# A change to a kernel

A Trainium2 kernel in Tile. Each change is traced through the code before it is run; then its result is given, and at the end why.

## The inputs

From the reference program:

~~~python
D_MODEL = 2048
BATCH = 1
SEQ = 256
DEPTH = 1
ATTN_HEADS = 8
HEAD_DIM = 128
ATTN_WIDTH = ATTN_HEADS * HEAD_DIM
CONV_WIDTH = D_MODEL // 2
CONV_K = 3
MOBA_BLOCK = 256
MOBA_TOP_K = 3
QUERY_CHUNK = 64
D_FF = 4 * D_MODEL
PLE_DIM = 256
RMS_EPS = 1e-6
IN_SIZES = (ATTN_WIDTH, ATTN_WIDTH, ATTN_WIDTH, CONV_WIDTH, CONV_WIDTH, CONV_WIDTH, D_MODEL, D_MODEL)
IN_COLS = sum(IN_SIZES)
N_MIXERS = 2
N_META = 16
CONV_WIDTH_2 = 31
HEAD_DIM_2 = 64
N_HEADS = D_MODEL // HEAD_DIM_2
N_KV_HEADS = N_HEADS // 8
GROUP = N_HEADS // N_KV_HEADS
WINDOW = 128
BLOCK = 128
N_BUCKETS = 32
MAX_DISTANCE = 128
D_FF_2 = ((8 * D_MODEL + 3 * 256 - 1) // (3 * 256)) * 256
QKV_WIDTH = (N_HEADS + 2 * N_KV_HEADS) * HEAD_DIM_2
LN_EPS = 1e-5
NEG_INF = -1e30
_drawn_inputs = setup_inputs
def setup_inputs(seed=0):
    out = dict(first_inputs(seed))
    for name, value in second_inputs(seed + 1).items():
        if name != "x":
            out[name + "_2"] = value
    return out
def setup_inputs(seed=0):
    import zlib
    import numpy as np
    out = dict(_drawn_inputs(seed))
    spreads = {}
    factors = {'g_q': 8.0,
     'g_k': 8.0,
     'g_ple': 8.0,
     'conv_b_in_2': 4.461,
     'conv_b_dw_2': 2.784,
     'conv_ln_g_2': 4.317,
     'conv_ln_b_2': 4.998,
     'conv_b_out_2': 3.063,
     'norm_mix_pre_2': 4.579,
     'norm_mix_post_2': 5.173,
     'norm_ffn_pre_2': 4.368,
     'norm_ffn_post_2': 6.367}
    for name, (base, spread) in spreads.items():
        noise = np.random.default_rng([zlib.crc32(name.encode()), seed]).standard_normal(out[name].shape)
        drawn = base * np.exp(spread * noise) if base else spread * noise
        out[name] = jnp.asarray(drawn.astype(out[name].dtype))
    for name, factor in factors.items():
        out[name] = (out[name] * factor).astype(out[name].dtype)
    return out
~~~

## The kernel

This version passes the check below.

~~~python
from contextlib import ExitStack
import numpy as np
import concourse.bass as bass
import concourse.tile as tile
from concourse import mybir
from concourse.masks import make_identity
F32 = mybir.dt.float32
F32R = mybir.dt.float32r
BF16 = mybir.dt.bfloat16
AF = mybir.ActivationFunctionType
ALU = mybir.AluOpType
AX = mybir.AxisListType
PSUM = bass.MemoryType.PSUM
P = 128
S = 256
D = 2048
KT = D // P
C = 512
NC4 = D // C
META = 16
SM = S + META
NH = 8
FF1 = 8192
FF2 = 5632
RMS_EPS = 1e-6
LN_EPS = 1e-5
TAPS = 31
PAD = TAPS - 1 - META
BIG = 3.0e38
ROWS = {}
def _rows():
    at = 0
    for name, n in (
        ("g_mix", 16), ("g_mlp", 16), ("g_ple", 16), ("g_pre", 16), ("ln_g", 16), ("ln_b", 16),
        ("g_fpre", 16), ("b_in", 32), ("b_dw", 16), ("g_q", 1), ("g_k", 1), ("w_conv", 24),
        ("w_dw", TAPS * 16),
    ):
        ROWS[name] = at
        at += n
    return at
NROWS = _rows()
NTAB = -(-NROWS // P)
W_CG_CHUNKS = [8, 9, 10, 11, 6, 7, 12, 13, 14, 15, 16, 17, 18, 19]
FF2_GROUPS = [(0, 8), (8, 8), (16, 6)]
CW = 256
POOL_TAPS, POOL_TAPS_LAST, PE_TAPS_LAST, LATE_TAPS = 4, 7, 16, 8
class Act(list):
    def __init__(self, tiles):
        super().__init__(tiles)
        self.pending = []
        self.ahead = 2
    def need(self, k):
        while self.pending and self.pending[0][0] <= k + self.ahead:
            self.pending.pop(0)[1]()
class Kernel:
    RAW, HL, LEAD = 3, 5, 3
    def __init__(self, ctx, tc, a):
        self.tc, self.nc, self.a = tc, tc.nc, a
        pool = lambda name, bufs, **kw: ctx.enter_context(tc.tile_pool(name=name, bufs=bufs, **kw))
        self.const = pool("const", 1)
        self.rawp = pool("raw", self.RAW)
        self.hlp = pool("hl", self.HL)
        self.actp = pool("act", 4)
        self.m8p = pool("m8", 4)
        self.t2p = pool("t2", 4)
        self.smp = pool("sm", 2)
        self.accp = pool("acc", 4, space=PSUM)
        self.tpp = pool("tp", 2, space=PSUM)
        self.auxp = pool("aux", 2, space=PSUM)
        self.units = []
        self.n_loaded = self.n_split = self.n_taken = 0
        self.raws, self.parts, self.halves = {}, {}, []
        self.todo = []
        self.limit = 1 << 30
        self.lead = self.LEAD
        self.pool_lo = set()
    def plan(self, ap, half_units=2, pool_lo=False):
        u = len(self.units)
        self.units.append((ap, half_units))
        for i in range(half_units):
            if pool_lo:
                self.pool_lo.add(len(self.halves))
            self.halves.append((u, i))
    def plan_pair(self, ap0, ap1, pool_lo=(False, False)):
        at = len(self.halves)
        self.plan(ap0, pool_lo=pool_lo[0])
        self.plan(ap1, pool_lo=pool_lo[1])
        h, on = self.halves[at:], [at + i in self.pool_lo for i in range(4)]
        self.halves[at:] = [h[0], h[2], h[1], h[3]]
        self.pool_lo -= set(range(at, at + 4))
        self.pool_lo |= {at + i for i, j in enumerate((0, 2, 1, 3)) if on[j]}
    def load(self):
        u = self.n_loaded
        if u >= len(self.units):
            return
        ap, n = self.units[u]
        raw = self.rawp.tile([P, 2 * 1024], F32, name=f"raw{u}", tag="raw")
        self.raws[u] = raw
        self.nc.sync.dma_start(raw[:, :n * 1024], ap)
        self.n_loaded += 1
    def split(self):
        i = self.n_split
        if i >= len(self.halves):
            return
        u, j = self.halves[i]
        while self.n_loaded <= u:
            self.load()
        raw = self.raws[u][:, j * 1024:(j + 1) * 1024]
        hi = self.hlp.tile([P, 1024], F32R, name=f"hi{i}", tag="hi")
        lo = self.hlp.tile([P, 1024], F32R, name=f"lo{i}", tag="lo")
        self.nc.scalar.activation(hi, raw, AF.Copy)
        eng = self.nc.gpsimd if i in self.pool_lo else self.nc.vector
        eng.tensor_tensor(lo, raw, hi.bitcast(F32), op=ALU.subtract)
        self.parts[i] = (hi, lo)
        self.n_split += 1
        if self.n_split < len(self.halves):
            while self.n_loaded < min(len(self.units), min(u for u, _ in self.halves[self.n_split:self.n_split + 3]) + self.RAW):
                self.load()
    def take(self):
        i = self.n_taken
        while self.n_split <= min(i + self.lead, self.limit - 1, len(self.halves) - 1):
            self.split()
        self.n_taken += 1
        due = [f for n, f in self.todo if n <= i]
        self.todo = [(n, f) for n, f in self.todo if n > i]
        for f in due:
            f()
        return self.parts.pop(i)
    def fill(self):
        while self.n_split < min(self.n_taken + self.LEAD, len(self.halves)):
            self.split()
    def later(self, n, f):
        self.todo.append((self.n_taken + n - 1, f))
    def flush(self):
        while self.todo:
            todo, self.todo = self.todo, []
            for _, f in todo:
                f()
    def small(self, tag, n=8, bufs=None):
        return self.smp.tile([P, n], F32, name=tag, tag=tag, **({"bufs": bufs} if bufs else {}))
    def t2(self, name):
        return self.t2p.tile([P, C], F32, name=name, tag="t2")
    def rows(self, name, i, n=1):
        at = ROWS[name] + i
        return self.tab[:, at:at + n]
    def sumsq(self, x, out, parts=P):
        junk = self.smp.tile([P, C], BF16, name="junk", tag="junk", bufs=1)
        self.nc.scalar.activation(junk[:parts, :x.shape[-1]], x, AF.Square, accum_out=out)
    def rstd(self, sums, out, power=-0.5, count=D, eps=RMS_EPS):
        parts, n = out.shape[0], out.shape[1]
        v = self.small("rs_v")[:parts]
        if sums.shape[-1] > n:
            self.nc.vector.reduce_sum(v[:, :n], sums, axis=AX.X)
            sums = v[:, :n]
        self.nc.vector.tensor_scalar(v[:, :n], sums, 1.0 / count, eps, op0=ALU.mult, op1=ALU.add)
        e = self.mhalf if power == -0.5 else self.mone
        self.nc.gpsimd.tensor_tensor(out, v[:, :n], e[:parts, :n], op=ALU.pow)
    def new_act(self, name, halves=2):
        return Act([self.actp.tile([P, 8, 2, SM], F32R, name=f"{name}{i}", tag="act") for i in range(halves)])
    def put(self, act, kt, off, src, n=1, scale=None, width=S):
        t = act[kt // 8]
        k = kt % 8
        hi = t[:, k:k + n, 0, off:off + width]
        lo = t[:, k:k + n, 1, off:off + width]
        if n == 1:
            hi, lo = t[:, k, 0, off:off + width], t[:, k, 1, off:off + width]
        if scale is None:
            self.nc.scalar.activation(hi, src, AF.Copy)
            self.nc.vector.tensor_tensor(lo, src, hi.bitcast(F32), op=ALU.subtract)
        else:
            self.nc.scalar.activation(hi, src, AF.Copy, scale=scale)
            self.nc.vector.scalar_tensor_tensor(lo, src, scale, hi.bitcast(F32), op0=ALU.mult, op1=ALU.subtract)
    def turn(self, srcs, act, kt0, gain, off=0):
        tps = []
        for jj in range(2):
            tp = self.tpp.tile([P, 2, S], F32, name="tp", tag="tp")
            for j in range(2):
                for h in range(2):
                    k = 2 * jj + j
                    self.nc.tensor.transpose(tp[:, j, h * P:(h + 1) * P], srcs[h][:, k * P:(k + 1) * P], self.ident)
            tps.append(tp)
        for j in range(2):
            for jj in range(2):
                k = kt0 + 2 * jj + j
                self.put(act, k, off, tps[jj][:, j, :], scale=self.rows(gain, k))
    def acc(self, name="acc"):
        return [self.accp.tile([P, C], F32, name=f"{name}{h}", tag="acc") for h in range(2)]
    def gemm(self, act, k0, nk, *outs, last=True):
        mm = self.nc.tensor.matmul
        for kk in range(0, nk, 2):
            for out in outs:
                act.need(k0 + kk)
                hi, lo = self.take()
                for j in range(2):
                    k = k0 + kk + j
                    act.need(k)
                    t, kq = act[k // 8], k % 8
                    st, en = kk + j == 0, last and kk + j == nk - 1
                    w_hi, w_lo = hi[:, j * C:(j + 1) * C], lo[:, j * C:(j + 1) * C]
                    for h in range(2):
                        s = slice(h * P, (h + 1) * P)
                        mm(out[h], t[:, kq, 0, s], w_hi, start=st, stop=False)
                        mm(out[h], t[:, kq, 0, s], w_lo, start=False, stop=False)
                        mm(out[h], t[:, kq, 1, s], w_hi, start=False, stop=en)
    def gemm_t(self, act, nk, n=1):
        mm = self.nc.tensor.matmul
        outs = [[self.accp.tile([P, 2, S], F32, name=f"acct{b}", tag="acc") for b in range(2)] for _ in range(n)]
        for kk in range(0, nk, 4):
            for out in outs:
                act.need(kk)
                hi, lo = self.take()
                for j in range(4):
                    k = kk + j
                    act.need(k)
                    x = act[k // 8][:, k % 8, :, :S]
                    for b in range(2):
                        c = slice(j * CW + b * P, j * CW + (b + 1) * P)
                        if k == 0:
                            mm(out[b], hi[:, c], x, start=True, stop=False)
                            mm(out[b][:, 0], lo[:, c], x[:, 0], start=False, stop=False)
                        else:
                            mm(out[b][:, 0], lo[:, c], x[:, 0], start=False, stop=False)
                            mm(out[b], hi[:, c], x, start=False, stop=k == nk - 1)
        ts = []
        for out in outs:
            t = self.t2("gt").rearrange("p (b s) -> p b s", b=2)
            for b in range(2):
                self.nc.scalar.activation(t[:, b], out[b][:, 1], AF.Copy)
            for b in range(2):
                self.nc.vector.tensor_tensor(t[:, b], out[b][:, 0], t[:, b], op=ALU.add)
            ts.append(t)
        return ts if n > 1 else ts[0]
    def bcast(self, rows):
        out = self.auxp.tile([P, len(rows), S], F32, name="bc", tag="aux")
        n = len(rows)
        for h in range(2):
            dg = self.smp.tile([P, 384], F32, name="dg", tag="w", bufs=5)
            for i, r in enumerate(rows):
                self.nc.vector.tensor_scalar(dg[:, i * P:(i + 1) * P], self.ident, r[:, h:h + 1], None, op0=ALU.mult)
            self.nc.tensor.matmul(out[:, :, h * P:(h + 1) * P], self.ones,
                                  dg[:, :n * P].rearrange("p (a b) -> p a b", a=n), start=True, stop=True)
        return out
    def over2(self, row):
        return row.unsqueeze(1).to_broadcast([P, 2, S])
    def setup(self):
        nc, a = self.nc, self.a
        warm = self.small("warm")
        nc.gpsimd.memset(warm, 0.0)
        nc.scalar.activation(warm, warm, AF.Copy)
        self.res = self.const.tile([P, 2, D], F32, name="res")
        x = a["x"].rearrange("(h p) d -> p h d", p=P)
        self.tab = self.const.tile([P, NTAB * P], F32, name="tab")
        raw = self.m8p.tile([P, 2064], F32, name="tab_raw", tag="m8")
        full = NROWS // P
        nc.scalar.dma_start(raw[:, :P], a["table"][:P, :])
        for n in range(NC4):
            nc.sync.dma_start(self.res[:, :, n * C:(n + 1) * C], x[:, :, n * C:(n + 1) * C])
            u, i = divmod(n, 2)
            if i == 0:
                self.raws[u] = self.rawp.tile([P, 2 * 1024], F32, name=f"raw{u}", tag="raw")
                self.n_loaded += 1
            c = slice(i * 1024, (i + 1) * 1024)
            nc.sync.dma_start(self.raws[u][:, c], self.units[u][0][:, c])
        nc.scalar.dma_start(raw[:, P:full * P].rearrange("p (i c) -> p i c", c=P),
                            a["table"][P:full * P, :].rearrange("(i p) c -> p i c", p=P))
        n = NROWS - full * P
        if n:
            nc.scalar.dma_start(raw[:n, full * P:(full + 1) * P], a["table"][full * P:, :])
        self.tab_raw = raw
        self.load()
        self.ident = self.const.tile([P, P], F32, name="ident")
        make_identity(nc, self.ident)
        self.ones = self.const.tile([P, P], F32, name="ones")
        nc.gpsimd.memset(self.ones, 1.0)
        self.mhalf = self.const.tile([P, 8], F32, name="mhalf")
        nc.gpsimd.memset(self.mhalf, -0.5)
        self.mone = self.const.tile([P, 8], F32, name="mone")
        nc.gpsimd.memset(self.mone, -1.0)
        self.mask = self.const.tile([P, P], F32, name="mask")
        nc.gpsimd.memset(self.mask, BIG)
        nc.gpsimd.affine_select(self.mask, self.mask, pattern=[[-1, P]], compare_op=ALU.is_ge, fill=-BIG, base=0,
                                channel_multiplier=1)
    def table(self, first, last):
        nc = self.nc
        tp = self.auxp.tile([P, C], F32, name="tp", tag="aux")
        for i in range(first, last):
            n = min(P, NROWS - i * P)
            nc.tensor.transpose(tp[:, (i - first) * P:(i - first) * P + n], self.tab_raw[:n, i * P:(i + 1) * P],
                                self.ident[:n, :n])
        w = min(last * P, NROWS) - first * P
        nc.vector.tensor_copy(self.tab[:, first * P:first * P + w], tp[:, :w])
    def chunk(self, t, n):
        return [t[:, h, n * C:(n + 1) * C] for h in range(2)]
    def stats(self, n, tag="stat"):
        if n == 0:
            self.stat = self.smp.tile([P, 2, NC4], F32, name=tag, tag="stat")
        for h in range(2):
            self.sumsq(self.res[:, h, n * C:(n + 1) * C], self.stat[:, h, n:n + 1])
    def row_scale(self, name, power=-0.5):
        r = self.const.tile([P, 2], F32, name=name)
        self.rstd(self.stat, r, power)
        return r
    def project_in(self):
        nc = self.nc
        xT = self.new_act("xT")
        r1 = self.const.tile([P, 2], F32, name="r1")
        self.lead = 1
        self.table(0, 1)
        self.split()
        def part(n):
            self.turn(self.chunk(self.res, n), xT, 4 * n, "g_mix")
            if n == 0:
                for i in range(1, NTAB, 4):
                    self.later(2, lambda i=i: self.table(i, min(i + 4, NTAB)))
            self.later(2, lambda: self.stats(n))
            if n == NC4 - 1:
                self.later(2, lambda: self.rstd(self.stat, r1))
                self.lead = self.LEAD
        xT.pending = [(4 * n, lambda n=n: part(n)) for n in range(NC4)]
        qk = self.actp.tile([P, 2, NH, S], F32, name="qk", tag="act")
        for i in range(4):
            ps = self.acc()
            self.gemm(xT, 0, KT, ps)
            if i == 0:
                g = self.rows("g_q", 0)
                nc.vector.tensor_scalar(g, g, float(P) ** -0.5, None, op0=ALU.mult)
            self.qk_norm(ps, r1, qk[:, i // 2], 4 * (i % 2), "g_q" if i < 2 else "g_k")
        v = self.m8p.tile([P, 2, 1024], F32, name="v", tag="m8")
        for i in range(2):
            ps = self.acc()
            self.gemm(xT, 0, KT, ps)
            for h in range(2):
                nc.scalar.activation(v[:, h, i * C:(i + 1) * C], ps[h], AF.Copy, scale=r1[:, h:h + 1])
        self.oT = self.new_act("oT", 1)
        for h in range(NH):
            self.later(1 + 3 * h, lambda h=h: self.attend(h, qk, v))
        bc = self.bcast([r1])
        r1b = self.smp.tile([P, S], F32, name="r1b", tag="bc", bufs=2)
        nc.vector.tensor_copy(r1b, bc[:, 0])
        r1s = self.smp.tile([P, S], F32, name="r1s", tag="bc", bufs=2)
        nc.vector.tensor_tensor(r1s, r1b, r1b, op=ALU.mult)
        cc = self.m8p.tile([P, 8, S], F32, name="cc", tag="m8")
        for i in range(4):
            t = self.gemm_t(xT, KT)
            nc.vector.tensor_tensor(cc[:, 2 * i:2 * i + 2], t, self.over2(r1s), op=ALU.mult)
        uT = self.m8p.tile([P, 8, S + 2], F32, name="uT", tag="m8")
        nc.gpsimd.memset(uT[:, :, 0:2], 0.0)
        cv = self.m8p.tile([P, 8, S], F32, name="cv", tag="m8")
        for i in range(4):
            t = self.gemm_t(xT, KT)
            nc.vector.tensor_tensor(uT[:, 2 * i:2 * i + 2, 2:2 + S], t, cc[:, 2 * i:2 * i + 2], op=ALU.mult)
            for k in range(3):
                for c in range(2 * i, 2 * i + 2):
                    w = self.rows("w_conv", k * 8 + c)
                    if k == 0:
                        nc.vector.tensor_scalar(cv[:, c], uT[:, c, 0:S], w, None, op0=ALU.mult)
                    else:
                        nc.vector.scalar_tensor_tensor(cv[:, c], uT[:, c, k:k + S], w, cv[:, c],
                                                       op0=ALU.mult, op1=ALU.add)
            nc.vector.tensor_tensor(cv[:, 2 * i:2 * i + 2], cv[:, 2 * i:2 * i + 2], self.over2(r1b), op=ALU.mult)
        self.yT = self.new_act("yT", 1)
        for i in range(4):
            t = self.gemm_t(xT, KT)
            nc.vector.tensor_tensor(t, t, cv[:, 2 * i:2 * i + 2], op=ALU.mult)
            self.put(self.yT, 2 * i, 0, t, n=2)
        self.sig = []
        for g in range(2):
            ts = [self.m8p.tile([P, 8, S], F32, name=f"sig{g}{h}", tag="m8") for h in range(2)]
            self.sig.append(ts)
            for i in range(8):
                t = self.gemm_t(xT, KT)
                nc.vector.tensor_tensor(t, t, self.over2(r1b), op=ALU.mult)
                j = 2 * i % 8
                nc.scalar.activation(ts[i // 4][:, j:j + 2], t, AF.Sigmoid)
    def qk_norm(self, ps, r1, dst, head0, gain):
        nc = self.nc
        fs = []
        for h in range(2):
            f = self.t2("f")
            nc.scalar.activation(f, ps[h], AF.Copy, scale=r1[:, h:h + 1])
            ss = self.small("qk_ss")
            for j in range(4):
                self.sumsq(f[:, j * P:(j + 1) * P], ss[:, j:j + 1])
            rs = self.small("qk_rs")
            self.rstd(ss[:, 0:4], rs[:, 0:4], count=P)
            nc.vector.tensor_tensor(f.rearrange("p (a b) -> p a b", a=4), f.rearrange("p (a b) -> p a b", a=4),
                                    rs[:, 0:4].unsqueeze(2).to_broadcast([P, 4, P]), op=ALU.mult)
            fs.append(f)
        def go():
            for jj in range(2):
                tp = self.tpp.tile([P, 2, S], F32, name="tp", tag="tp")
                for j in range(2):
                    for h in range(2):
                        k = 2 * jj + j
                        nc.tensor.transpose(tp[:, j, h * P:(h + 1) * P], fs[h][:, k * P:(k + 1) * P], self.ident)
                nc.scalar.activation(dst[:, head0 + 2 * jj:head0 + 2 * jj + 2, :], tp, AF.Copy, scale=self.rows(gain, 0))
        self.later(3, go)
    def attend(self, hd, qk, v):
        nc = self.nc
        q, k = qk[:, 0, hd], qk[:, 1, hd]
        sc = self.auxp.tile([P, 384], F32, name="sc", tag="aux")
        nc.tensor.matmul(sc[:, 0:128], q[:, 0:128], k[:, 0:128], start=True, stop=True)
        nc.tensor.matmul(sc[:, 128:384], q[:, 128:256], k, start=True, stop=True)
        pr = self.smp.tile([P, 384], F32, name="pr", tag="w", bufs=5)
        st = self.small("at_st")
        nc.vector.tensor_tensor(pr[:, 0:128], sc[:, 0:128], self.mask, op=ALU.min)
        nc.vector.tensor_copy(pr[:, 128:256], sc[:, 128:256])
        nc.vector.tensor_tensor(pr[:, 256:384], sc[:, 256:384], self.mask, op=ALU.min)
        for b, s in enumerate((slice(0, 128), slice(128, 384))):
            nc.vector.reduce_max(st[:, b:b + 1], pr[:, s], axis=AX.X)
        nc.vector.tensor_scalar(st[:, 2:4], st[:, 0:2], -1.0, None, op0=ALU.mult)
        for b, s in enumerate((slice(0, 128), slice(128, 384))):
            nc.scalar.activation(pr[:, s], pr[:, s], AF.Exp, bias=st[:, 2 + b:3 + b], accum_out=st[:, 4 + b:5 + b])
        nc.vector.reciprocal(st[:, 6:8], st[:, 4:6])
        for b, s in enumerate((slice(0, 128), slice(128, 384))):
            nc.vector.tensor_scalar(pr[:, s], pr[:, s], st[:, 6 + b:7 + b], None, op0=ALU.mult)
        def turn():
            tp = self.auxp.tile([P, 384], F32, name="pt", tag="aux")
            for i in range(3):
                nc.tensor.transpose(tp[:, i * P:(i + 1) * P], pr[:, i * P:(i + 1) * P], self.ident)
            pt = self.smp.tile([P, 384], F32, name="ptT", tag="w", bufs=5)
            nc.scalar.activation(pt, tp, AF.Copy)
            def out():
                o = self.auxp.tile([P, S], F32, name="o", tag="aux")
                c = slice(hd * P, (hd + 1) * P)
                nc.tensor.matmul(o, v[:, 0, c], pt[:, 0:256], start=True, stop=False)
                nc.tensor.matmul(o[:, 128:256], v[:, 1, c], pt[:, 256:384], start=False, stop=True)
                self.put(self.oT, hd, 0, o)
            self.later(1, out)
        self.later(2, turn)
    def merge(self):
        nc = self.nc
        mT = self.new_act("mT")
        for i in range(8):
            j = 2 * i % 8
            t = self.gemm_t(self.oT, 8)
            nc.vector.tensor_tensor(t, t, self.sig[0][i // 4][:, j:j + 2], op=ALU.mult)
            y = self.gemm_t(self.yT, 8)
            nc.vector.tensor_tensor(y, y, self.sig[1][i // 4][:, j:j + 2], op=ALU.mult)
            nc.vector.tensor_tensor(t, t, y, op=ALU.add)
            self.put(mT, 2 * i, 0, t, n=2)
        rT = self.new_act("rT")
        for n in range(NC4):
            ps = self.acc()
            self.gemm(mT, 0, KT, ps)
            self.residual(n, ps)
            self.later(2, lambda n=n: self.turn(self.chunk(self.res, n), rT, 4 * n, "g_mlp"))
        return rT
    def residual(self, n, ps, scale=None, stats=True):
        for h in range(2):
            r = self.res[:, h, n * C:(n + 1) * C]
            if scale is None:
                self.nc.vector.tensor_tensor(r, ps[h], r, op=ALU.add)
            else:
                self.nc.vector.scalar_tensor_tensor(r, ps[h], scale[:, h:h + 1], r, op0=ALU.mult, op1=ALU.add)
        if stats:
            self.stats(n)
    def mlp(self, rT):
        nc = self.nc
        r2 = self.row_scale("r2", -1.0)
        groups = FF1 // D
        for g in range(groups):
            fT = self.new_act("fT")
            for i in range(8):
                t = self.gemm_t(rT, KT)
                nc.vector.scalar_tensor_tensor(t, t, 0.0, t, op0=ALU.max, op1=ALU.mult)
                self.put(fT, 2 * i, 0, t, n=2)
            if g == groups - 1:
                pT = self.new_act("pT")
            for n in range(NC4):
                ps = self.acc()
                self.gemm(fT, 0, KT, ps)
                self.residual(n, ps, r2, stats=g == groups - 1)
                if g == groups - 1:
                    self.later(2, lambda n=n: self.turn(self.chunk(self.res, n), pT, 4 * n, "g_ple"))
        return pT
    def embed(self, pT):
        nc = self.nc
        r3 = self.row_scale("r3")
        pe = self.pe
        for n in range(NC4):
            ps = self.acc()
            self.gemm(pT, 0, KT, ps)
            sg = []
            for h in range(2):
                t = self.t2("sg")
                nc.scalar.activation(t, ps[h], AF.Sigmoid, scale=r3[:, h:h + 1])
                sg.append(t)
            ps = self.acc()
            self.gemm(pe, 0, 2, ps)
            for h in range(2):
                nc.vector.tensor_tensor(sg[h], ps[h], sg[h], op=ALU.mult)
                r = self.res[:, h, n * C:(n + 1) * C]
                nc.vector.tensor_tensor(r, r, sg[h], op=ALU.add)
            self.stats(n)
        r4 = self.row_scale("r4")
        hT = self.new_act("hT")
        for q in range(2):
            self.put(hT, 8 * q, 0, self.meta[:, 8 * q * META:8 * (q + 1) * META], n=8, width=META)
        def part(n):
            hs = []
            for h in range(2):
                t = self.t2("hn")
                nc.vector.tensor_scalar(t, self.res[:, h, n * C:(n + 1) * C], r4[:, h:h + 1], None, op0=ALU.mult)
                hs.append(t)
            self.turn(hs, hT, 4 * n, "g_pre", off=META)
        hT.pending = [(4 * n, lambda n=n: part(n)) for n in range(NC4)]
        return hT
    def load_ple(self):
        nc = self.nc
        raw = self.m8p.tile([P, 2, 256], F32, name="p_raw", tag="m8")
        nc.gpsimd.dma_start(raw, self.a["p"].rearrange("(h p) d -> p h d", p=P))
        self.pe = Act([self.m8p.tile([P, 2, 2, S], F32R, name="pe", tag="m8")])
        def go():
            tp = self.tpp.tile([P, 2, S], F32, name="tp", tag="tp")
            for j in range(2):
                for h in range(2):
                    nc.tensor.transpose(tp[:, j, h * P:(h + 1) * P], raw[:, h, j * P:(j + 1) * P], self.ident)
            self.put(self.pe, 0, 0, tp, n=2)
        self.later(8, go)
    def load_meta(self):
        nc = self.nc
        raw = self.m8p.tile([P, 2064], F32, name="meta_raw", tag="m8")
        m = raw[:META, :D]
        nc.gpsimd.dma_start(m, self.a["meta"])
        self.meta = self.const.tile([P, KT * META], F32, name="meta")
        def go():
            st = self.small("meta_st")
            for n in range(NC4):
                self.sumsq(m[:, n * C:(n + 1) * C], st[:META, n:n + 1], META)
            r = self.small("meta_r")
            self.rstd(st[:META, 0:4], r[:META, 0:1])
            nc.vector.tensor_scalar(m, m, r[:META, 0:1], None, op0=ALU.mult)
            def turn():
                tp = self.tpp.tile([P, KT, META], F32, name="tp", tag="tp")
                for k in range(KT):
                    nc.tensor.transpose(tp[:, k, :], m[:, k * P:(k + 1) * P], self.ident[:META, :META])
                g = self.rows("g_pre", 0, KT).unsqueeze(2).to_broadcast([P, KT, META])
                nc.vector.tensor_tensor(self.meta.rearrange("p (k m) -> p k m", k=KT), tp, g, op=ALU.mult)
            self.later(3, turn)
        self.later(8, go)
    def conv_block(self, hT):
        nc = self.nc
        mm = nc.tensor.matmul
        vs = [self.m8p.tile([P, 8, S], F32, name=f"vs{h}", tag="m8") for h in range(2)]
        self.vs = vs
        self.bo = self.broadcast_row("b_out")
        self.gp = self.broadcast_row("g_post")
        self.bst = [self.const.tile([P, 8, 6], F32, name=f"bst{h}") for h in range(2)]
        diag = self.actp.tile([P, PE_TAPS_LAST, P], F32, name="diag", tag="act")
        for blks in [(b,) for b in range(KT)]:
            pas = [[self.accp.tile([P, C], F32, name="pa", tag="acc")[:, :SM] for _ in range(2)] for _ in blks]
            if blks[0] == KT - 1:
                self.limit = self.n_taken + 4
            for k0 in range(0, KT, 4):
                for pa in pas:
                    hT.need(k0)
                    hi, lo = self.take()
                    for j in range(4):
                        k = k0 + j
                        hT.need(k)
                        t, kq = hT[k // 8], k % 8
                        for g in range(2):
                            c = slice(j * CW + g * P, j * CW + (g + 1) * P)
                            mm(pa[g], hi[:, c], t[:, kq, 0, :], start=k == 0, stop=False)
                            mm(pa[g], hi[:, c], t[:, kq, 1, :], start=False, stop=False)
                            mm(pa[g], lo[:, c], t[:, kq, 0, :], start=False, stop=k == KT - 1)
                i = 4 * (blks[0] - 2) + k0 // 4
                if 0 <= i < PE_TAPS_LAST:
                    nc.scalar.activation(diag[:, i], self.ident, AF.Copy,
                                         scale=self.rows("w_dw", (TAPS - 1 - i) * 16 + KT - 1))
            for blk, pa in zip(blks, pas):
                self.taps(blk, pa, diag)
        self.limit = 1 << 30
        self.late()
        self.flush()
        return self.layer_norm()
    def taps(self, blk, pa, diag):
        nc = self.nc
        last = blk == KT - 1
        sg = self.t2("sg")[:, :SM]
        nc.scalar.activation(sg, pa[1], AF.Sigmoid, bias=self.rows("b_in", 16 + blk))
        u = self.smp.tile([P, 384], F32, name="u31", tag="w", bufs=5)
        nc.vector.memset(u[:, :PAD], 0.0)
        nc.vector.scalar_tensor_tensor(u[:, PAD:PAD + SM], pa[0], self.rows("b_in", blk), sg, op0=ALU.add, op1=ALU.mult)
        if blk < KT - 1:
            self.split()
        if blk:
            self.late()
        out = self.vs[blk // 8][:, blk % 8]
        w = lambda t: self.rows("w_dw", t * 16 + blk)
        x = lambda t: u[:, t:t + S]
        n_pool = POOL_TAPS_LAST if last else POOL_TAPS
        end = TAPS - (PE_TAPS_LAST if last else 0)
        two, prod = self.t2("two"), self.t2("prod")
        nc.scalar.activation(two[:, :S], x(0), AF.Identity, scale=w(0), bias=self.rows("b_dw", blk))
        nc.scalar.activation(two[:, S:], x(1), AF.Copy, scale=w(1))
        if last:
            ps = self.tpp.tile([P, S], F32, name="pt", tag="tp")
            for t in range(end, TAPS):
                nc.tensor.matmul(ps, diag[:, TAPS - 1 - t], x(t), start=t == end, stop=t == TAPS - 1)
        c = [prod[:, :S], prod[:, S:]]
        for n in range(n_pool):
            if n > 1:
                c.append(self.smp.tile([P, 384], F32, name="prod", tag="w", bufs=5)[:, :S])
            nc.scalar.activation(c[n], x(2 + n), AF.Copy, scale=w(2 + n))
            if last and n:
                nc.gpsimd.tensor_tensor(c[0], c[0], c[n], op=ALU.add)
        if not last:
            def sums():
                for n in range(1, n_pool):
                    nc.gpsimd.tensor_tensor(c[0], c[0], c[n], op=ALU.add)
            self.later(1, sums)
        cs = [self.auxp.tile([P, S], F32, name=f"cs{i}", tag="aux") for i in range(2)]
        acc = [two[:, :S], two[:, S:]]
        def run(t0, t1):
            for t in range(t0, t1):
                o = out if t == end - 1 else cs[t % 2]
                nc.vector.scalar_tensor_tensor(o, x(t), w(t), acc[t % 2], op0=ALU.mult, op1=ALU.add)
                acc[t % 2] = o
        def rest():
            run(mid, end)
            nc.vector.tensor_tensor(out, acc[end % 2], out, op=ALU.add)
            nc.vector.tensor_tensor(out, out, c[0], op=ALU.add)
            if last:
                nc.vector.tensor_tensor(out, ps, out, op=ALU.add)
        mid = end if last else end - LATE_TAPS
        run(2 + n_pool, mid)
        self.late = rest
        if blk % 2 == 0:
            return
        def go():
            tp = self.tpp.tile([P, 2, 2, P], F32, name="tp", tag="tp")
            for j in range(2):
                v = self.vs[blk // 8][:, blk % 8 - 1 + j]
                for h in range(2):
                    nc.tensor.transpose(tp[:, h, j], v[:, h * P:(h + 1) * P], self.ident)
            for h in range(2):
                nc.vector.bn_stats(self.bst[h][:, blk // 2], tp[:, h].rearrange("p a b -> p (a b)"))
        self.later(7, go)
    def layer_norm(self):
        nc = self.nc
        mv = self.const.tile([P, 2, 2], F32, name="mv")
        lr = self.const.tile([P, 2], F32, name="lr")
        for h in range(2):
            nc.vector.bn_aggr(mv[:, h, :], self.bst[h])
        bm = self.bcast([mv[:, :, 0]])
        self.rstd(mv[:, :, 1], lr, count=1, eps=LN_EPS)
        self.fill()
        br = self.bcast([lr])
        sT = self.new_act("sT")
        made = {}
        pair = lambda k: self.vs[k // 8][:, k % 8:k % 8 + 2]
        def center(k, op, by):
            if k < KT:
                nc.vector.tensor_tensor(pair(k), pair(k), self.over2(by[:, 0]), op=op)
        def gate(k):
            if k < KT:
                v = pair(k)
                sg = made[k] = self.t2("sg").rearrange("p (a b) -> p a b", a=2)
                for j in range(2):
                    g, b = self.rows("ln_g", k + j), self.rows("ln_b", k + j)
                    nc.scalar.activation(sg[:, j], v[:, j], AF.Sigmoid, scale=g, bias=b)
                    nc.vector.tensor_scalar(v[:, j], v[:, j], g, b, op0=ALU.mult, op1=ALU.add)
                center(k + 2, ALU.mult, br)
                nc.vector.tensor_tensor(sg, v, sg, op=ALU.mult)
        def part(k):
            self.put(sT, k, 0, made[k], n=2)
            gate(k + 2)
            center(k + 6, ALU.subtract, bm)
        for k in (0, 2, 4):
            center(k, ALU.subtract, bm)
        center(0, ALU.mult, br)
        gate(0)
        sT.ahead = 1
        sT.pending = [(k, lambda k=k: part(k)) for k in range(0, KT, 2)]
        return sT
    def broadcast_row(self, name):
        t = self.m8p.tile([P, 2064], F32, name=name, tag="m8")
        self.nc.gpsimd.dma_start(t[:, :D], self.a[name].to_broadcast([P, D]))
        return t
    def conv_out(self, sT):
        nc = self.nc
        bo, gp = self.bo, self.gp
        us = [self.m8p.tile([P, 2064], F32, name=f"u2{h}", tag="m8") for h in range(2)]
        st = self.smp.tile([P, 2, NC4], F32, name="stat", tag="stat")
        def gain(n):
            s = slice(n * C, (n + 1) * C)
            for h in range(2):
                nc.gpsimd.tensor_tensor(us[h][:, s], us[h][:, s], gp[:, s], op=ALU.mult)
        for ns in ((0, 1), (2,), (3,)):
            pss = [self.acc() for _ in ns]
            self.gemm(sT, 0, KT, *pss)
            for n, ps in zip(ns, pss):
                s = slice(n * C, (n + 1) * C)
                for h in range(2):
                    nc.vector.tensor_tensor(us[h][:, s], ps[h], bo[:, s], op=ALU.add)
                    self.sumsq(us[h][:, s], st[:, h, n:n + 1])
                if n < NC4 - 1:
                    gain(n)
        self.stat = st
        r5 = self.row_scale("r5")
        gain(NC4 - 1)
        gT = self.new_act("gT")
        def add(n):
            if n < NC4:
                s = slice(n * C, (n + 1) * C)
                for h in range(2):
                    r = self.res[:, h, s]
                    nc.vector.scalar_tensor_tensor(r, us[h][:, s], r5[:, h:h + 1], r, op0=ALU.mult, op1=ALU.add)
        def part(n):
            add(n + 1)
            self.turn(self.chunk(self.res, n), gT, 4 * n, "g_fpre")
            self.later(1, lambda: self.stats(n))
            if n == NC4 - 1:
                self.later(1, lambda: self.rstd(self.stat, self.r6))
                self.later(3, lambda: nc.vector.tensor_copy(self.r6b, self.bcast([self.r6])[:, 0]))
        self.r6 = self.const.tile([P, 2], F32, name="r6")
        self.r6b = self.smp.tile([P, S], F32, name="r6b", tag="bc", bufs=2)
        add(0)
        gT.pending = [(4 * n, lambda n=n: part(n)) for n in range(NC4)]
        return gT
    def swiglu(self, gT):
        nc = self.nc
        r6b = self.r6b
        ys = [self.m8p.tile([P, 2064], F32, name=f"ys{h}", tag="m8") for h in range(2)]
        gf = self.broadcast_row("g_fpost")
        st = self.smp.tile([P, 2, NC4], F32, name="stat", tag="stat")
        for gi, (c0, nch) in enumerate(FF2_GROUPS):
            fT = self.new_act("fT")
            for n in range(nch):
                if gi == n == 0:
                    z, u = self.gemm_t(gT, KT, 2)
                else:
                    z, u = self.gemm_t(gT, KT), None
                nc.vector.tensor_tensor(z, z, self.over2(r6b), op=ALU.mult)
                sg = self.t2("sg").rearrange("p (a b) -> p a b", a=2)
                nc.scalar.activation(sg, z, AF.Sigmoid)
                nc.vector.tensor_tensor(z, z, sg, op=ALU.mult)
                u = u or self.gemm_t(gT, KT)
                nc.vector.tensor_tensor(u, u, self.over2(r6b), op=ALU.mult)
                nc.vector.tensor_tensor(u, u, z, op=ALU.mult)
                self.put(fT, 2 * n, 0, u, n=2)
            end = gi == len(FF2_GROUPS) - 1
            for n in range(NC4):
                if end and n == NC4 - 1:
                    break
                s = slice(n * C, (n + 1) * C)
                ps = self.acc()
                self.gemm(fT, 0, 2 * nch, ps)
                for h in range(2):
                    if gi == 0:
                        nc.scalar.activation(ys[h][:, s], ps[h], AF.Copy)
                    else:
                        nc.vector.tensor_tensor(ys[h][:, s], ps[h], ys[h][:, s], op=ALU.add)
                    if end:
                        self.sumsq(ys[h][:, s], st[:, h, n:n + 1])
                        nc.gpsimd.tensor_tensor(ys[h][:, s], ys[h][:, s], gf[:, s], op=ALU.mult)
        self.stat = st
        self.finish(fT, 2 * nch, ys, gf, st)
    def finish(self, fT, nk, ys, gf, st):
        nc = self.nc
        n = NC4 - 1
        s = slice(n * C, (n + 1) * C)
        ps = self.acc()
        split = max(0, nk - 2 * self.HL)
        self.gemm(fT, 0, split, ps, last=False)
        parts = {k: self.take() for k in range(split, nk, 2)}
        r7 = self.const.tile([P, 2], F32, name="r7")
        for h in range(2):
            for k in range(split, nk):
                hi, lo = parts[k - k % 2]
                t, kq, c = fT[k // 8], k % 8, slice(k % 2 * C, (k % 2 + 1) * C)
                x = t[:, kq, :, h * P:(h + 1) * P]
                nc.tensor.matmul(ps[h], x[:, 0], hi[:, c], start=k == 0, stop=False)
                nc.tensor.matmul(ps[h], x[:, 0], lo[:, c], start=False, stop=False)
                nc.tensor.matmul(ps[h], x[:, 1], hi[:, c], start=False, stop=k == nk - 1)
            y, yg = ys[h][:, s], self.t2("yg")
            nc.vector.tensor_tensor(y, ps[h], y, op=ALU.add)
            self.sumsq(y, st[:, h, n:n + 1])
            nc.vector.tensor_tensor(yg, y, gf[:, s], op=ALU.mult)
            self.rstd(st[:, h:h + 1], r7[:, h:h + 1])
            out = self.a["out"][h * P:(h + 1) * P, :]
            for i in range(NC4):
                q = slice(i * C, (i + 1) * C)
                r, y = self.res[:, h, q], ys[h][:, q] if i < NC4 - 1 else yg
                if i < NC4 - 1:
                    nc.vector.scalar_tensor_tensor(r, y, r7[:, h:h + 1], r, op0=ALU.mult, op1=ALU.add)
                else:
                    nc.scalar.activation(y, y, AF.Copy, scale=r7[:, h:h + 1])
                    nc.gpsimd.tensor_tensor(r, y, r, op=ALU.add)
                nc.sync.dma_start(out[:, q], r)
    def schedule_stream(self):
        a = self.a
        for n in range(6):
            for k in range(4):
                self.plan(a["w_qkv"][n, k])
        for n in range(28):
            for k in range(2):
                self.plan(a["w_cg"][n, k])
        for n in range(8):
            self.plan(a["w_attn_out"][n, 0])
            self.plan(a["w_conv_out"][n, 0])
        for n in range(NC4):
            for k in range(4):
                self.plan(a["w_o"][n, k])
        for g in range(FF1 // D):
            for n in range(8):
                for k in range(2):
                    self.plan(a["w_up"][8 * g + n, k])
            for n in range(NC4):
                for k in range(4):
                    self.plan(a["w_down"][n, 4 * g + k])
        for n in range(NC4):
            for k in range(4):
                self.plan(a["w_gate"][n, k])
            self.plan(a["w_proj"][n, 0], 1)
        for n in range(KT):
            for k in range(2):
                self.plan(a["c_in"][n, k], pool_lo=True)
        for k in range(4):
            self.plan_pair(a["c_out"][0, k], a["c_out"][1, k], (True, k == 0))
        for n in range(2, NC4):
            for k in range(4):
                self.plan(a["c_out"][n, k])
        for c0, nch in FF2_GROUPS:
            for n in range(c0, c0 + nch):
                if n == 0:
                    for k in range(2):
                        self.plan_pair(a["f_gate"][0, k], a["f_up"][0, k])
                    continue
                for w in ("f_gate", "f_up"):
                    for k in range(2):
                        self.plan(a[w][n, k])
            for n in range(NC4):
                for k in range(c0 // 2, (c0 + nch) // 2):
                    self.plan(a["f_down"][n, k])
    def build(self):
        self.schedule_stream()
        self.setup()
        self.project_in()
        rT = self.merge()
        self.load_ple()
        self.load_meta()
        pT = self.mlp(rT)
        hT = self.embed(pT)
        sT = self.conv_block(hT)
        gT = self.conv_out(sT)
        self.swiglu(gT)
def _blocks(w, rows=4, width=C):
    k, n = w.shape
    t = w.reshape(k // (P * rows), rows, P, n // width, width).transpose(3, 0, 2, 1, 4)
    return np.ascontiguousarray(t).reshape(n // width, k // (P * rows), P, rows * width)
def _layout(i):
    f = lambda name: np.asarray(i[name])
    out = {"x": f("x")[0], "p": f("p")[0, 0], "meta": f("meta_tokens_2")}
    w_in = f("w_in")[0].reshape(D, 20, C)
    out["w_qkv"] = _blocks(w_in[:, :6].reshape(D, -1))
    out["w_cg"] = _blocks(w_in[:, W_CG_CHUNKS].reshape(D, -1), 8, CW)
    for to, of, rows, width in (
        ("w_attn_out", "w_attn_out", 8, CW), ("w_conv_out", "w_conv_out", 8, CW), ("w_o", "w_o", 4, C),
        ("w_up", "w_up", 8, CW), ("w_down", "w_down", 4, C), ("w_gate", "w_ple_gate", 4, C),
        ("w_proj", "w_ple_proj", 2, C), ("c_out", "conv_w_out_2", 4, C), ("f_gate", "ffn_w_gate_2", 8, CW),
        ("f_up", "ffn_w_up_2", 8, CW), ("f_down", "ffn_w_down_2", 4, C),
    ):
        out[to] = _blocks(f(of)[0], rows, width)
    ci = f("conv_w_in_2")[0].reshape(D, 2, KT, P).transpose(0, 2, 1, 3).reshape(D, 2 * D)
    out["c_in"] = _blocks(ci, 8, CW)
    table = [f(n).reshape(-1, P) for n in (
        "g_mix", "g_mlp", "g_ple", "norm_mix_pre_2", "conv_ln_g_2", "conv_ln_b_2", "norm_ffn_pre_2", "conv_b_in_2",
        "conv_b_dw_2", "g_q", "g_k", "w_conv", "conv_w_dw_2")]
    out["table"] = np.concatenate(table)
    out["b_out"] = f("conv_b_out_2").reshape(1, D)
    out["g_post"] = f("norm_mix_post_2").reshape(1, D)
    out["g_fpost"] = f("norm_ffn_post_2").reshape(1, D)
    return {k: np.ascontiguousarray(v) for k, v in out.items()}
def kernel(**inputs):
    import concourse.bacc as bacc
    from concourse.bass_utils import run_bass_kernel_spmd
    nc = bacc.Bacc("TRN2", target_bir_lowering=False, num_devices=1)
    arrays = _layout(inputs)
    aps = {
        n: nc.dram_tensor(f"in_{n}", v.shape, mybir.dt.from_np(v.dtype), kind="ExternalInput").ap()
        for n, v in arrays.items()
    }
    aps["out"] = nc.dram_tensor("out", (S, D), F32, kind="ExternalOutput").ap()
    with tile.TileContext(nc) as tc, ExitStack() as ctx, tc.manual_schedule():
        Kernel(ctx, tc, aps).build()
    r = run_bass_kernel_spmd(nc, [{f"in_{n}": v for n, v in arrays.items()}], core_ids=[0])
    return r.results[0]["out"].reshape(1, S, D)
~~~

## The check

Each version is built for the chip and then run in the instruction-level simulator with its race detector on. The run must end, and the outputs must be finite and agree with the reference within bounds. A version can fail by a data race, a semaphore race, a deadlock, NaN or inf, wrong values, a read of memory that it has not written, or a refusal by the build. The simulator fills memory that was never written with NaN and refuses most reads of bytes that still belong to an earlier tile. Tile gives a tile its slot at its first write; tiles of one tag take their slots in the order in which the code first writes them, while other ready work may be reordered; a deadlock over slots is found when the kernel is built.

## Change 1, to the kernel above

~~~diff
--- before.py
+++ after.py
@@ -230,6 +230,10 @@
                 self.nc.vector.tensor_tensor(t[:, b], out[b][:, 0], t[:, b], op=ALU.add)
             ts.append(t)
         return ts if n > 1 else ts[0]
+    def warm(self, n):
+        t = self.tpp.tile([P, P], F32, name="warm", tag="tp")
+        for _ in range(n):
+            self.nc.tensor.matmul(t, self.ident, self.ident, start=True, stop=True)
     def bcast(self, rows):
         out = self.auxp.tile([P, len(rows), S], F32, name="bc", tag="aux")
         n = len(rows)
@@ -305,6 +309,7 @@
         xT = self.new_act("xT")
         r1 = self.const.tile([P, 2], F32, name="r1")
         self.lead = 1
+        self.warm(6)
         self.table(0, 1)
         self.split()
         def part(n):
@@ -493,6 +498,7 @@
                 r = self.res[:, h, n * C:(n + 1) * C]
                 nc.vector.tensor_tensor(r, r, sg[h], op=ALU.add)
             self.stats(n)
+        self.warm(12)
         r4 = self.row_scale("r4")
         hT = self.new_act("hT")
         for q in range(2):
@@ -658,18 +664,20 @@
             if k < KT:
                 v = pair(k)
                 sg = made[k] = self.t2("sg").rearrange("p (a b) -> p a b", a=2)
+                z = self.t2("z").rearrange("p (a b) -> p a b", a=2)
                 for j in range(2):
                     g, b = self.rows("ln_g", k + j), self.rows("ln_b", k + j)
                     nc.scalar.activation(sg[:, j], v[:, j], AF.Sigmoid, scale=g, bias=b)
-                    nc.vector.tensor_scalar(v[:, j], v[:, j], g, b, op0=ALU.mult, op1=ALU.add)
+                    nc.vector.tensor_scalar(z[:, j], v[:, j], g, b, op0=ALU.mult, op1=ALU.add)
                 center(k + 2, ALU.mult, br)
-                nc.vector.tensor_tensor(sg, v, sg, op=ALU.mult)
+                nc.vector.tensor_tensor(sg, z, sg, op=ALU.mult)
         def part(k):
             self.put(sT, k, 0, made[k], n=2)
+            center(k + 4, ALU.subtract, bm)
             gate(k + 2)
-            center(k + 6, ALU.subtract, bm)
-        for k in (0, 2, 4):
-            center(k, ALU.subtract, bm)
+        center(0, ALU.subtract, bm)
+        center(2, ALU.subtract, bm)
+        self.warm(12)
         center(0, ALU.mult, br)
         gate(0)
         sT.ahead = 1
@@ -699,6 +707,7 @@
                 if n < NC4 - 1:
                     gain(n)
         self.stat = st
+        self.warm(8)
         r5 = self.row_scale("r5")
         gain(NC4 - 1)
         gT = self.new_act("gT")
@@ -767,6 +776,9 @@
         self.gemm(fT, 0, split, ps, last=False)
         parts = {k: self.take() for k in range(split, nk, 2)}
         r7 = self.const.tile([P, 2], F32, name="r7")
+        base = self.small("r7b")
+        nc.vector.reduce_sum(base[:, :2], st[:, :, :n], axis=AX.X)
+        nc.vector.tensor_scalar(base[:, :2], base[:, :2], 1.0 / D, RMS_EPS, op0=ALU.mult, op1=ALU.add)
         for h in range(2):
             for k in range(split, nk):
                 hi, lo = parts[k - k % 2]
@@ -779,17 +791,14 @@
             nc.vector.tensor_tensor(y, ps[h], y, op=ALU.add)
             self.sumsq(y, st[:, h, n:n + 1])
             nc.vector.tensor_tensor(yg, y, gf[:, s], op=ALU.mult)
-            self.rstd(st[:, h:h + 1], r7[:, h:h + 1])
+            v = self.small("r7v")[:, h:h + 1]
+            nc.vector.tensor_scalar(v, st[:, h, n:n + 1], 1.0 / D, base[:, h:h + 1], op0=ALU.mult, op1=ALU.add)
+            nc.gpsimd.tensor_tensor(r7[:, h:h + 1], v, self.mhalf[:, h:h + 1], op=ALU.pow)
             out = self.a["out"][h * P:(h + 1) * P, :]
-            for i in range(NC4):
-                q = slice(i * C, (i + 1) * C)
-                r, y = self.res[:, h, q], ys[h][:, q] if i < NC4 - 1 else yg
-                if i < NC4 - 1:
-                    nc.vector.scalar_tensor_tensor(r, y, r7[:, h:h + 1], r, op0=ALU.mult, op1=ALU.add)
-                else:
-                    nc.scalar.activation(y, y, AF.Copy, scale=r7[:, h:h + 1])
-                    nc.gpsimd.tensor_tensor(r, y, r, op=ALU.add)
-                nc.sync.dma_start(out[:, q], r)
+            for c0, c1 in ((0, 256), (256, 512), (512, 1024), (1024, 1536), (1536, 2048)):
+                r, y = self.res[:, h, c0:c1], ys[h][:, c0:c1] if c1 < D else yg
+                nc.vector.scalar_tensor_tensor(r, y, r7[:, h:h + 1], r, op0=ALU.mult, op1=ALU.add)
+                nc.sync.dma_start(out[:, c0:c1], r)
     def schedule_stream(self):
         a = self.a
         for n in range(6):
~~~

### Trace

1. The hunks in order.
 - New method `warm(n)`: one `[P, P]` F32 tile of `tpp` (tag "tp"), `n` matmuls of `self.ident` by itself.
 - `project_in`: `self.warm(6)` before `self.table(0, 1)`.
 - `embed`: `self.warm(12)` between the last `stats` and `row_scale("r4")`.
 - `layer_norm`: `gate` gains a second "t2" tile `z`; the centring of pairs moves from `k + 6` after the gate to `k + 4` before it; only pairs 0 and 2 are centred up front; `self.warm(12)`.
 - `conv_out`: `self.warm(8)` before `row_scale("r5")`.
 - `finish`: new tag "r7b" holds the sum of three columns; "r7v" and a `pow` replace `rstd`.
 - `finish`: five output pieces in place of four, all on VectorE.

2. Operands of `warm`. Stationary and moving are both `self.ident`, `[128, 128]` F32 in SBUF, and the output is 128 fp32 columns, 512 bytes of one bank. An fp32 matmul already exists as `self.ones` by `dg` in `bcast`. `ident` is written by `make_identity` in `setup`, which `build` calls before `project_in`, so the first read follows its writer. The name `warm` in `setup` is a local variable and does not replace the method.

3. Does a PSUM tile that nobody reads hold its slot for ever? A release depends on a tile's accessors, and here these are only the matmuls. `junk` in `sumsq` is likewise written and never read, with one buffer, and is allocated at every call; its slot does come back. The "tp" tag has 2 slots of one bank; PSUM is 4 + 2 + 2 = 8 banks, unchanged, since `[P, P]` is smaller than `[P, 2, S]`.

4. Could `warm` take a "tp" slot that a held tile needs? Four places:
 - In `project_in` no "tp" tile has been written before; the table uses "aux".
 - In `embed`, each earlier `turn` allocates its two tiles and reads both through `put` within the same call, so nothing stays open between calls.
 - In `layer_norm`, the last block's `ps` (tag "tp") is read by `rest`, which `self.late()` runs before `self.flush()` and before `layer_norm`; each `go` reads its own tile in `bn_stats`.
 - In `conv_out` the last gemm is over, and the first `turn` for `gT` comes later.
 At most two are open at any moment, so no cycle of slots forms.

5. Does the repeated write race with anything? All `n` matmuls are TensorE, from one tiling, into one bank; the Trainium skill's page on TensorE says matmuls start and complete in program order. Each has `start=True`, so the bits cleared belong to that tile's own bank, and no open accumulation group shares a bank with it: groups in "acc" and "aux" live in other banks, and the last block's `ps` in "tp" is finished and read before. The next `turn` tile on that slot waits for the release.

6. Centring in `layer_norm`, run by hand. Before: `center(0, subtract)`, `center(2, subtract)`, `center(0, mult)`, `gate(0)`. `gate(0)` ends with `center(2, mult)`, and pair 2 is already centred. `part(0)`: `put` pair 0, `center(4, subtract)`, `gate(2)` with `center(4, mult)`: right order. `part(6)`: `center(10, subtract)`, `gate(8)`, `center(10, mult)`. `part(10)`: `center(14, subtract)`, `gate(12)`, `center(14, mult)`. `part(12)`: `center(16)` does nothing by `if k < KT`, `gate(14)` has `center(16)` void. `part(14)`: both void. Every pair gets one subtraction, then one multiplication, then its gate.

7. The last use of `bm` moves from `part(8)` to `part(10)`. Could its "aux" slot be claimed in between? `bm` and `br` fill both slots. `br` was already read up to `part(10)` through `gate(12)`, and the next "aux" tile is the `bcast` of `r6`, queued inside `gT`'s parts, after the whole of `sT`. No claim falls in the window.

8. Values in `gate`. Formerly `v` became `v*g + b` in place after the sigmoid read it. Now `z[:, j]` gets it, both halves j = 0 and 1, and `sg = z * sg` reads all 512 written columns. `made[k]` is still `sg`. Is the old in-place value of `vs` read anywhere else? After `gate(k)` no `center` returns to pair k, and `conv_out` reads only `sT`; the result is the same arithmetic.

9. The "t2" tag has 4 slots, and the demand per gate doubles. First writes: sg0, z0, sg2, z2, then sg4. sg0's last read is `put` in `part(0)`, issued before `gate(2)`; sg4 comes in `part(2)`. z0's last read is in `gate(0)`. Each wanted slot therefore waits only on earlier work. The `two` of the last block is read in `taps` and its `prod` last in `rest`, before this.

10. `m8`: `vs0`, `vs1`, `bo`, `gp` occupy the four slots; `us` need the `vs` slots. The first write of `us` follows `self.gemm(sT, 0, KT, ...)`, which has called `need(15)` and so run `part(14)`. All `vs` accesses precede it.

11. SBUF bytes per partition, padded to 32:
 - const: res 16384, tab 6 × 512 = 3072, ident, ones and mask 1536, mhalf and mone 64, nine small ones 288, meta 1024, bst 384, together 22752.
 - raw 24576, hl 40960, act 4 × 17408 = 69632, m8 4 × 8256 = 33024, t2 8192.
 - sm: junk 1024, w 7680, bc 2048, eight small tags at 64 = 512, together 11264; the new "r7b" and "r7v" add 128.
 Total 210528, against about 208 KiB: about 2,300 bytes remain.

12. `finish` statistics. `st` is `[P, 2, 4]`, `n` is 3, so `st[:, :, :3]` reduces to `[P, 2]`, the shape of `base[:, :2]`. Are columns 0 to 2 written? In `swiglu` the last group runs `self.sumsq(..., st[:, h, n:n + 1])` for n = 0, 1, 2 and breaks at 3: yes. Then `base = sum/2048 + eps`. For each `h`, `sumsq` writes column 3 before `v = st[:, h, 3]/2048 + base[:, h]`: the mean of all four plus eps once, as `rstd` had it. `v` is column `h` of a fresh tile, written then read at the same column.

13. Legality: `tensor_scalar` takes an immediate and one `[P, 1]` fp32 pointer; the Trainium skill's VectorE page allows a scalar operand of either kind, and only two pointers must share a dtype. The `pow` on GpSimd has SBUF operands as in `rstd`, and `mhalf[:, h:h + 1]` is filled with -0.5.

14. Output: pieces 0–256, 256–512, 512–1024, 1024–1536, 1536–2048 cover D once. For `c1 < D` it reads `ys`, already multiplied by `gf` for n = 0, 1, 2; for the last it reads `yg`, 512 wide, as the slice is. The removed ScalarE and GpSimd pair computed the same `yg*r7 + r`. Each DMA reads `r` after its VectorE write, a tracked dependency; the regions are disjoint.

15. Weighing: no fault was found. The riskiest access is the second "t2" tile `z` on the four slots, closed by z's last read in its own gate and by `self.put(sT, k, 0, made[k], n=2)` standing before `gate(k + 4)`; next is the moved centring, closed by `center(k + 4, ALU.subtract, bm)` before `gate(k + 2)`. The forecast is that the version passes.

Verdict before the run: it passes the check (chance of passing: 94 in 100).

### Result

The version passed the check.

## Why change 1 passed

A near version deadlocked:

~~~text
DeadlockException: Deadlock detected!
Tile warm_14556 (needed by I-14557, InstMatmult from kernel.py::236) is waiting for a slot of tag 'aux' of pool 'aux' (bufs=2); all of that tag's slots are held by bc_14521, bc_14545.
Tile hi585_14641 (needed by I-14643, InstActivation from kernel.py::111) is waiting for a slot of tag 'hi' of pool 'hl' (bufs=5); all of that tag's slots are held by hi580_14531, hi581_14535, hi582_14539, hi583_14596, hi584_14625.
Tile raw297_14672 (needed by I-14673, InstDMACopy from kernel.py::99) is waiting for a slot of tag 'raw' of pool 'raw' (bufs=3); all of that tag's slots are held by raw294_14296, raw295_14543, raw296_14600.
[cut]
~~~

From that version to this one:

~~~diff
--- before.py
+++ after.py
@@ -232,5 +232,5 @@
         return ts if n > 1 else ts[0]
     def warm(self, n):
-        t = self.auxp.tile([P, P], F32, name="warm", tag="aux")
+        t = self.tpp.tile([P, P], F32, name="warm", tag="tp")
         for _ in range(n):
             self.nc.tensor.matmul(t, self.ident, self.ident, start=True, stop=True)
@@ -674,6 +674,6 @@
         def part(k):
             self.put(sT, k, 0, made[k], n=2)
+            center(k + 4, ALU.subtract, bm)
             gate(k + 2)
-            center(k + 4, ALU.subtract, bm)
         center(0, ALU.subtract, bm)
         center(2, ALU.subtract, bm)
~~~

The easiest break is `self.warm(12)` in `layer_norm`. Both slots of tag "aux" are then held by the results of `bm = self.bcast(...)` and `br = self.bcast(...)`, and `center` reads these until `part(10)`, called only as the following gemm goes on. The line that keeps this right is `t = self.tpp.tile([P, P], F32, name="warm", tag="tp")`: no "tp" tile is still in use there.

In the near version the tile was `self.auxp.tile(...)`. The message shows it: `warm_14556` wants an "aux" slot, held by `bc_14521` and `bc_14545`, likely `bm` and `br`. The rest is a likely cycle: the gemm matmuls queue behind the warm ones on TensorE, so hi580 to hi584 are not freed; `hi585_14641` waits in `split`, and the sigmoids and puts behind it on ScalarE hold back the last reads of `bm` and `br`. The rule comes from the message: when all of a tag's slots are held, a tile gets one only when a holder of that tag lets go.

The second differing line is another matter. With `gate(k + 2)` first, its `center(k + 4, ALU.mult, br)` precedes the subtraction, giving v·br − bm instead of (v − bm)·br. That version stopped at the build, so this was not run.

On a chip. No chip run of this version is shown, and a pass in the simulator leaves that open.

The trace in hindsight. The forecast was right. Step 4 decided it, by finding "tp" free at every `warm`; step 7 noted that `bm` and `br` fill both "aux" slots, though it did not connect that with where `warm` allocates. Step 6 closed the order of centring, the other place where the near version differed. Recounted: 210528 bytes, about 2,300 left; 682 table rows, so 6 blocks; the last `bm` read in `part(10)`. The pass settles the doubts on the four "t2" slots and on `base` and `v` in `finish`.

To carry over. When a throwaway PSUM tile is added, list which tiles of its tag are still to be read at each call, and whether those reads come only after work queued behind the new instruction. When a centring step moves, check that its subtraction still precedes the scaling inside the helper it now neighbours.
